# A change to a kernel

A Trainium2 kernel in raw Bass. Each change is traced through the code before it is run; then its result is given, and at the end why.

## The inputs

From the reference program:

~~~python
D_MODEL = 2048
BATCH = 1
SEQ = 512
DEPTH = 2
N_MIXERS = 2
N_A_LAYERS = (DEPTH + 1) // 2
N_B_LAYERS = DEPTH // 2
EPS = 1e-6
EXPAND = 2
CHUNK = 128
A_WIDTH = EXPAND * D_MODEL
A_GROUPS = 16
A_GROUP_DIM = A_WIDTH // A_GROUPS
B_HEAD_DIM = 128
B_HEADS = D_MODEL // B_HEAD_DIM
B_WIDTH = B_HEADS * B_HEAD_DIM
Q_BLOCK = 128
FORGET_BIAS_MEAN = 3.0
kernel_name = "hybrid_gmlp_fox_interleaved"
_drawn_inputs = setup_inputs
def setup_inputs(seed: int = 0) -> dict:
    key = jax.random.key(seed)
    ks = jax.random.split(key, 13)
    f32 = jnp.float32
    x = jax.random.normal(ks[0], (BATCH, SEQ, D_MODEL), f32)
    a_norm_g = 1.0 + 0.05 * jax.random.normal(ks[1], (N_A_LAYERS, D_MODEL), f32)
    a_w_in = jax.random.normal(ks[2], (N_A_LAYERS, D_MODEL, 3 * A_WIDTH), f32) * D_MODEL ** -0.5
    a_v_norm_g = 1.0 + 0.05 * jax.random.normal(ks[3], (N_A_LAYERS, A_WIDTH), f32)
    a_w_s = jax.random.normal(ks[4], (N_A_LAYERS, A_GROUPS, CHUNK, CHUNK), f32) * CHUNK ** -0.5
    a_b_s = 1.0 + 0.1 * jax.random.normal(ks[5], (N_A_LAYERS, A_GROUPS, CHUNK), f32)
    a_w_out = jax.random.normal(ks[6], (N_A_LAYERS, A_WIDTH, D_MODEL), f32) * A_WIDTH ** -0.5
    b_norm_g = 1.0 + 0.05 * jax.random.normal(ks[7], (N_B_LAYERS, D_MODEL), f32)
    b_w_in = jax.random.normal(ks[8], (N_B_LAYERS, D_MODEL, 4 * B_WIDTH + B_HEADS), f32) * D_MODEL ** -0.5
    b_f_bias = FORGET_BIAS_MEAN + 0.5 * jax.random.normal(ks[9], (N_B_LAYERS, B_HEADS), f32)
    b_q_norm_g = 1.0 + 0.05 * jax.random.normal(ks[10], (N_B_LAYERS, B_HEAD_DIM), f32)
    b_k_norm_g = 1.0 + 0.05 * jax.random.normal(ks[11], (N_B_LAYERS, B_HEAD_DIM), f32)
    b_w_out = jax.random.normal(ks[12], (N_B_LAYERS, B_WIDTH, D_MODEL), f32) * B_WIDTH ** -0.5
    return {"x": x, "a_norm_g": a_norm_g, "a_w_in": a_w_in, "a_v_norm_g": a_v_norm_g,
            "a_w_s": a_w_s, "a_b_s": a_b_s, "a_w_out": a_w_out,
            "b_norm_g": b_norm_g, "b_w_in": b_w_in, "b_f_bias": b_f_bias,
            "b_q_norm_g": b_q_norm_g, "b_k_norm_g": b_k_norm_g, "b_w_out": b_w_out}
def setup_inputs(seed=0):
    import zlib
    import numpy as np
    out = dict(_drawn_inputs(seed))
    spreads = {}
    factors = {'a_v_norm_g': 4.413, 'b_norm_g': 3.763, 'b_q_norm_g': 7.548, 'b_k_norm_g': 8.0}
    for name, (base, spread) in spreads.items():
        noise = np.random.default_rng([zlib.crc32(name.encode()), seed]).standard_normal(out[name].shape)
        drawn = base * np.exp(spread * noise) if base else spread * noise
        out[name] = __import__('jax').numpy.asarray(drawn.astype(out[name].dtype))
    for name, factor in factors.items():
        out[name] = (out[name] * factor).astype(out[name].dtype)
    return out
~~~

## The kernel

This version passes the check below. Parts that the changes do not touch are left out, as marked.

~~~python
from contextlib import ExitStack
import concourse.bass as bass
from concourse import mybir
F32 = mybir.dt.float32
F32R = mybir.dt.float32r
BF16 = mybir.dt.bfloat16
ACT = mybir.ActivationFunctionType
ALU = mybir.AluOpType
AX = mybir.AxisListType
ds = bass.ds
P = 128
EPS = 1e-6
def build_trunk(nc, x, a_norm_g, a_w_in, a_v_norm_g, a_w_s, a_b_s, a_w_out,
                b_norm_g, b_w_in, b_f_bias, b_q_norm_g, b_k_norm_g, b_w_out, out):
    SEQ, D = x.shape[1], x.shape[2]
    NT = SEQ // P
    KC = D // P
    AW = a_w_out.shape[1]
    G = a_w_s.shape[1]
    GD = AW // G
    H = b_f_bias.shape[1]
    HD = b_q_norm_g.shape[1]
    FB = 512
    NF = D // FB
    VB = AW // FB
    R = 4
    LEAD = R - 1
    X1 = FB // P
    OK = GD // P
    assert (NT, NF, GD, HD, OK, SEQ) == (4, 4, 256, P, 2, 512) and G == H == 16 == KC
    OT = NF * OK
    SCALE = float(HD) ** -0.5
    NEG = -1e30
    A0 = VB * KC
    AL = A0 + KC
    APAIR = 2 * (KC + OT)
    AE = AL + (G // 2 - 1) * APAIR
    B0 = AE + KC + 2 * OT
    BL = B0 + KC
    BPAIR = 2 * KC + OT
# ... lines 41 to 45 left out
    assert LAST == NF * 4
    assert A0 % R == AL % R == APAIR % R == AE % R == B0 % R == BPAIR % R == 0
# ... lines 48 to 51 left out
    a_out = a_w_out[0]
# ... lines 53 to 55 left out
    cum_dram = nc.dram_tensor("cum_rows", [H, SEQ], F32).ap()
    with ExitStack() as ctx:
        def sb(name, shape, dt=F32):
            return ctx.enter_context(nc.sbuf_tensor(name, shape, dt))
        def sem(name):
            return ctx.enter_context(nc.semaphore(name))
        acc = sb("acc", [P, NT, D])
        xh = sb("xh", [P, KC, SEQ], F32R)
        xl = sb("xl", [P, KC, SEQ], F32R)
        v_all = sb("v_all", [P, G * NT * GD])
# ... lines 66 to 73 stand in the diff
        ident = sb("ident", [P, P])
        ident_b = sb("ident_b", [P, P], BF16)
# ... lines 76 to 85 stand in the diff
        rstd = sb("rstd", [P, NT])
        hrstd = sb("hrstd", [P, NT])
        vsq = sb("vsq", [P, NT, VB])
        vms = sb("vms", [P, 2, NT])
        vrstd = sb("vrstd", [P, NT])
        qkss = sb("qkss", [P, NT, 2])
        qkms = sb("qkms", [P, NT, 2])
        qkr = sb("qkr", [P, NT, 2])
        nmax = sb("nmax", [P, NT])
# ... lines 95 to 101 stand in the diff
            at[0] += n
            return ap.rearrange(pattern, **sizes) if pattern else ap
        qk = part(NT * 2 * HD, "p (t s d) -> p t s d", t=NT, s=2)
        vn = part(NT * HD, "p (t d) -> p t d", t=NT)
        zb = part(NT * HD, "p (t d) -> p t d", t=NT)
        yb = part(NT * HD, "p (t d) -> p t d", t=NT)
        qT = part(SEQ)
        kT = part(SEQ)
# ... lines 110 to 112 left out
        cum_row = part(2 * SEQ, "p (b s) -> p b s", b=2)
# ... lines 114 to 117 left out
        rstd_row, f_lin, f_abs, f_min, f_log, f_one, cum_T = (part(SEQ)[0:H, :] for _ in range(7))
# ... lines 119 to 121 left out
        assert at[0] <= G * NT * GD
        y_last, y_last_lo = xh[:, KC - OK:, :], xl[:, KC - OK:, :]
        wf_hi, wf_lo = yh[:, 0, 0:KC * H], yl[:, 0, 0:KC * H]
        ps = [ctx.enter_context(nc.psum_tensor(f"ps{i}", [P, 4, 512], F32)) for i in range(2)]
        w_loaded = [sem(f"w_loaded{s}") for s in range(R)]
        hi_ready = sem("hi_ready")
        lo_ready = sem("lo_ready")
# ... lines 129 to 138 stand in the diff
        ssx_ready = sem("ssx_ready")
        msx_ready = sem("msx_ready")
        rstd_ready = sem("rstd_ready")
        hrstd_ready = sem("hrstd_ready")
        v_out = sem("v_out")
        vsq_ready = sem("vsq_ready")
# ... lines 145 to 151 stand in the diff
        ws_T_ready = sem("ws_T_ready")
# ... lines 153 to 159 stand in the diff
        y_ready = sem("y_ready")
        yT_psum = sem("yT_psum")
        yh_ready = sem("yh_ready")
        yl_ready = sem("yl_ready")
        sum_out = sem("sum_out")
# ... lines 165 to 205 left out
        def _(sp):
            def load(n, i, src, first=False):
                s = i % R
                if not first:
                    sp.wait_ge(lo_ready, n + (i - R + 1))
# ... lines 211 to 213 left out
                sp.dma_start(dst, src).then_inc(w_loaded[s], 16)
# ... lines 215 to 217 left out
            def a_block(n, off, g):
                for k in range(KC):
                    load(n, off + k, a_uz[k * P:(k + 1) * P, :, ds(g * GD, GD)])
# ... lines 221 to 239 left out
            with sp.Fori(0, G // 2 - 1) as j:
# ... lines 241 to 244 left out
                out_proj(n, 2 * KC + OT, a_out, j * (2 * GD) + GD)
            a_block(AE, 0, G - 1)
            out_proj(AE, KC, a_out, (G - 2) * GD)
            out_proj(AE, KC + OT, a_out, (G - 1) * GD)
# ... lines 249 to 257 left out
            for f, S, heads in LAST_BLOCKS:
                for h in heads:
                    load(BE, i, b_out[h * HD:(h + 1) * HD, f * FB:(f + 1) * FB])
                    i += 1
            for f in range(NF - 1):
                sp.wait_ge(bank_added, (NF + f + 1) * NT)
                sp.dma_start(out_t[:, :, f * FB:(f + 1) * FB],
                             acc[:, :, f * FB:(f + 1) * FB]).then_inc(out_stored, 16)
            for t in range(NT):
                sp.wait_ge(bank_added, (2 * NF - 1) * NT + t + 1)
                sp.dma_start(out_t[:, t, D - FB:D], acc[:, t, D - FB:D]).then_inc(out_stored, 16)
            sp.wait_ge(out_stored, 16 * (NF - 1 + NT))
        @block.gpsimd
        def _(pool):
            pool.memset(ident[:, :], 0.0).then_inc(const_ready, 1)
# ... lines 273 to 276 left out
            for m in (ident, ident_b):
# ... lines 278 to 281 left out
            def power(dst, src, n):
                return pool.tensor_tensor(dst, src, mhalf[:, 0:n], ALU.pow)
            pool.wait_ge(msx_ready, 1)
            power(rstd[:, :], msx[:, :], NT).then_inc(rstd_ready, 1)
# ... lines 286 to 296 stand in the diff
                pool.affine_select(out=ws_raw[:, s, :], in_=ws_raw[:, s, :], compare_op=ALU.is_ge,
                                   fill=0.0, base=0, pattern=[[-1, P]], channel_multiplier=1)\
# ... lines 299 to 312 stand in the diff
            pool.dma_start(fb_col[0:H, :], b_f_bias.rearrange("a h -> h a")).then_inc(gains_loaded, 16)
            pool.dma_start(wf_raw.rearrange("p (k h) -> p k h", h=H), b_f).then_inc(wf_loaded, 16)
            pool.memset(f_one, 1.0).then_inc(const_ready, 1)
            pool.wait_ge(msx_ready, 2)
            pool.wait_ge(hrstd_ready, 1)
            power(rstd[:, :], msx[:, :], NT).then_inc(rstd_ready, 1)
# ... lines 319 to 321 left out
            def load_cum(h, s, first=False):
                if not first:
                    pool.wait_ge(logits, (h - 1) * NT)
                pool.dma_start(cum_row[:, s, :], cum_dram[ds(h, 1), :].broadcast_to([P, SEQ]))\
# ... lines 326 to 329 left out
            load_cum(0, 0, first=True)
            load_cum(1, 1, first=True)
# ... lines 332 to 334 left out
                for s in range(2):
                    load_cum(j * 2 + s, s)
                    head_power(j * 2 + s)
        @block.scalar
# ... lines 339 to 346 stand in the diff
                s = i % R
                act.wait_ge(w_loaded[s], q * 16 + (i // R * 16 + 16))
                if not first:
                    act.wait_ge(tile_used, n + (i - R + 1))
                act.activation(w_hi[:, s, :], w_raw[:, s, :], ACT.Copy).then_inc(hi_ready, 1)
            def step(n, q, i):
                split(n, q, i + LEAD)
            def x_high(k, gain, done, S=1):
                act.wait_ge(xT_ready, done + k + 1)
                act.activation(xh[:, k, :], ps[S][:, k % 4, :], ACT.Copy,
                               scale=gain[:, k:k + 1]).then_inc(xh_ready, 1)
            def x_square(t, done):
# ... lines 359 to 365 stand in the diff
            split(0, 0, 2, first=True)
            for k in (2, 3):
                x_high(k, a_gain, 0)
            for k in range(KC):
                split(0, 0, k + LEAD, first=k + LEAD < R)
                if 4 <= k + 3 < KC:
                    x_high(k + 3, a_gain, 0)
# ... lines 373 to 377 left out
            def v_leave(n, i, S, b):
                act.wait_ge(tile_used, n + i)
                for t in range(NT):
                    act.activation(v[:, ds(b * 2, 2), t, :], ps[S][:, t, :].rearrange("p (g d) -> p g d", g=2),
                                   ACT.Gelu_apprx_tanh, scale=rstd[:, t:t + 1]).then_inc(v_out, 1)
# ... lines 383 to 389 stand in the diff
            for k in range(KC):
                step(KC, KC // R, k)
            v_leave(KC, KC, 1, 1)
            with act.Fori(1, VB // 2) as j:
                for e in range(2):
                    n, q = j * (2 * KC), j * (2 * KC // R)
# ... lines 396 to 431 stand in the diff
                out_steps(n, q, KC)
# ... lines 433 to 440 stand in the diff
                if k + 4 < KC:
                    x_high(k + 4, b_gain, KC)
                if k in (3, 5, 7, 9):
                    x_square((k - 3) // 2, NT)
                elif k == 10:
                    act.wait_ge(wf_loaded, 16)
                    act.activation(wf_hi, wf_raw, ACT.Copy).then_inc(wf_hi_ready, 1)
                elif k == 13:
# ... lines 449 to 451 left out
                    act.activation(f_abs, f_abs, ACT.Exp, scale=-1.0).then_inc(f_act, 1)
                    act.wait_ge(f_act, 2)
                    act.activation(f_abs, f_abs, ACT.Ln, bias=1.0).then_inc(f_act, 1)
            def head_leave(n, i, h, S):
                act.wait_ge(tile_used, n + i)
                act.wait_ge(yb_ready, h)
                for t in range(NT):
                    ins = act.activation(zb[:, t, :], ps[S][:, t, 3 * HD:4 * HD], ACT.Tanh,
                                         scale=hrstd[:, t:t + 1])
                ins.then_inc(tanh_b, 1)
                for t in range(NT):
                    ins = act.activation(vn[:, t, :], ps[S][:, t, 2 * HD:3 * HD], ACT.Copy,
                                         scale=rstd[:, t:t + 1])
                ins.then_inc(v_b, 1)
            def head_squares(h):
                act.wait_ge(qk_out, h + 1)
                act.wait_ge(probsT_psum, h)
                for t in range(NT):
                    for s in range(2):
                        ins = act.activation(probs[:, (2 * t + s) * P:(2 * t + s + 1) * P], qk[:, t, s, :],
                                             ACT.Square, scale=rstd[:, t:t + 1],
                                             accum_out=qkss[:, t, s:s + 1])
                ins.then_inc(qkss_ready, 1)
            def q_turned(h, O):
                act.wait_ge(qkT_psum, h * 2 + 1)
                act.activation(qT, ps[O][:, 0, :], ACT.Copy).then_inc(qT_ready, 1)
# ... lines 478 to 482 left out
                        .then_inc(probs_ready, 1)
            def probs_turned(h, O):
                act.wait_ge(probsT_psum, h + 1)
# ... lines 486 to 492 stand in the diff
                    step(n, q, off + k)
                    if k == 1:
                        head_squares(h - 1)
# ... lines 496 to 501 left out
                    elif k == 12:
                        y_turned(h - 1, 1 - S, hi)
                head_leave(n, off + KC, h, S)
            act.wait_ge(rstd_ready, 2)
            act.wait_ge(hrstd_ready, 2)
            head_leave(B0, KC, 0, 0)
            with act.Fori(0, H // 2 - 2) as j:
                n, q = j * BPAIR + BL, j * (BPAIR // R) + BL // R
                b_block(n, q, 0, j * 2 + 1, 1, yh[:, 0, :])
                b_block(n, q, KC, j * 2 + 2, 0, yh[:, 1, :])
                for i in range(OT):
                    step(n, q, 2 * KC + i)
            q = BE // R
            b_block(BE, q, 0, H - 3, 1, yh[:, 0, :])
            b_block(BE, q, KC, H - 2, 0, yh[:, 1, :])
            b_block(BE, q, 2 * KC, H - 1, 1, xh[:, 0, :])
            for i in range(LAST - LEAD):
# ... lines 519 to 527 left out
                elif i == 9:
                    y_turned(H - 1, 0, xh[:, 1, :])
        @block.tensor
        def _(pe):
            def tile(n, i, S, hi, lo, start, stop):
                s = i % R
                pe.wait_ge(lo_ready, n + (i + 1))
                for t in range(NT):
                    a, b = hi[:, t * P:(t + 1) * P], lo[:, t * P:(t + 1) * P]
                    pe.matmul(ps[S][:, t, :], a, w_hi[:, s, :], start=start, stop=False)
                    pe.matmul(ps[S][:, t, :], a, w_lo[:, s, :], start=False, stop=False)
                    mm = pe.matmul(ps[S][:, t, :], b, w_hi[:, s, :], start=False, stop=stop)
# ... lines 540 to 545 stand in the diff
                for t in range(NT):
                    mm = pe.transpose(ps[S][:, k % 4, t * P:(t + 1) * P],
                                      acc[:, t, k * P:(k + 1) * P], ident[:, :])
                mm.then_inc(xT_ready, 1)
            pe.wait_ge(const_ready, 7)
            pe.wait_ge(a_rows_loaded, 16)
            pe.transpose(ps[0][:, 0, 0:KC], a_rows[:, :], ident[0:KC, 0:KC]).then_inc(rows_T, 1)
# ... lines 553 to 561 stand in the diff
                for c in (2, 3) if k == 0 else (k + 3,):
                    if c < KC:
                        if c < X1:
# ... lines 565 to 568 left out
            for k in range(KC):
                in_tile(KC, k, k, 1)
            with pe.Fori(1, VB // 2) as j:
                for S in range(2):
                    pe.wait_ge(v_out, j * (2 * NT) + (S * NT - NT))
                    for k in range(KC):
                        in_tile(j * (2 * KC), S * KC + k, k, S)
# ... lines 576 to 607 stand in the diff
                for f in range(NF):
                    for gate in gates[f]:
                        pe.wait_ge(*gate)
                    for k in range(OK):
                        tile(n, off + f * OK + k, sets[f], hi[:, k, :], lo[:, k, :], k == 0, k == OK - 1)
                        if f * OK + k in inside:
                            inside[f * OK + k]()
            def a_out(n, off, g, S, count, leaves, inside={}, hi=yh, lo=yl):
                out_proj(n, off, [1 - S, S, 1 - S, S], hi, lo,
                         [[(yl_ready, count)],
                          [leaves],
                          [(sum_out, g * NF + 1)],
                          [(sum_out, g * NF + 2)]],
# ... lines 621 to 630 stand in the diff
                n = j * APAIR + AL
                for e in range(2):
                    g, S, off = j * 2 + (e + 1), 1 - e, e * (KC + OT)
                    a_block(n, off, g, S)
                    pe.wait_ge(mix_ready, g + 1)
                    a_out(n, off + KC, g, S, g, (block_out, g + 1))
# ... lines 637 to 650 stand in the diff
                pe.wait_ge(xl_ready, KC + max(k + 1, 4))
                in_tile(B0, k, k, 0)
                if k == 0:
                    pe.wait_ge(sum_out, S0)
                if k + 4 < KC:
                    turn_x(k + 4, KC)
                if k == 12:
                    pe.wait_ge(xl_ready, 2 * KC)
                    pe.wait_ge(rstd_ready, 2)
                    for t in range(NT):
                        mm = pe.transpose(ps[1][0:H, 1, t * P:(t + 1) * P],
                                          rstd[:, t:t + 1].broadcast_to([P, H]), ident[:, :])
                    mm.then_inc(rstdT_psum, 1)
                    pe.wait_ge(wf_lo_ready, 1)
                    for c in range(KC):
                        f_hi, f_lo = wf_hi[:, c * H:(c + 1) * H], wf_lo[:, c * H:(c + 1) * H]
                        o = ps[1][0:H, 0, :]
                        pe.matmul(o, f_hi, xh[:, c, :], start=(c == 0), stop=False)
                        pe.matmul(o, f_hi, xl[:, c, :], start=False, stop=False)
                        mm = pe.matmul(o, f_lo, xh[:, c, :], start=False, stop=(c == KC - 1))
                    mm.then_inc(f_psum, 1)
            pe.wait_ge(cumT_ready, 1)
            for t in range(NT):
                mm = pe.transpose(ps[1][:, 2, t * H:(t + 1) * H], cum_T[:, t * P:(t + 1) * P],
                                  ident[0:H, 0:H])
            mm.then_inc(cumc_psum, 1)
            def turn_qk(h, O):
                pe.wait_ge(heads_out, h + 1)
                pe.wait_ge(qk_normed, h + 1)
                for s in range(2):
                    for t in range(NT):
                        mm = pe.transpose(ps[O][:, s, t * P:(t + 1) * P], qk[:, t, s, :], ident[:, :])
                    mm.then_inc(qkT_psum, 1)
# ... lines 684 to 691 left out
            def turn_probs(h, O):
                pe.wait_ge(probs_ready, h * NT + NT)
                for b in range(NB):
                    mm = pe.transpose(ps[O][:, b // 4, b % 4 * P:(b % 4 + 1) * P],
                                      probs[:, b * P:(b + 1) * P], ident[:, :])
                mm.then_inc(probsT_psum, 1)
            def attend(h, O):
                pe.wait_ge(probsT_act, h + 1)
                pe.wait_ge(probsT_dve, h + 1)
                for i in range(NT):
                    for c in range(i + 1):
                        b = row_at[i] + c * P
                        mm = pe.matmul(ps[O][:, 3, i * P:(i + 1) * P], probs_T[:, b:b + P],
                                       vn[:, c, :], start=(c == 0), stop=(c == i))
                mm.then_inc(attended, 1)
            def turn_yb(h, O):
                pe.wait_ge(yb_ready, h + 1)
                for t in range(NT):
                    mm = pe.transpose(ps[O][:, 0, t * P:(t + 1) * P], yb[:, t, :], ident[:, :])
                mm.then_inc(yT_psum, 1)
            def b_block(n, off, h, S, added=None):
                for k in range(KC):
                    in_tile(n, off + k, k, S)
                    if k == 3 and added is not None:
                        pe.wait_ge(sum_out, added)
# ... lines 717 to 727 left out
            with pe.Fori(0, H // 2 - 2) as j:
                n = j * BPAIR + BL
                pe.wait_ge(sum_out, j * NF + (S0 - 1))
                b_block(n, 0, j * 2 + 1, 1, added=j * NF + S0)
                pe.wait_ge(yl_ready, j * 2 + (G + 1))
# ... lines 733 to 739 left out
            pe.wait_ge(sum_out, S1 - 1)
            b_block(BE, 0, H - 3, 1, added=S1)
            pe.wait_ge(yl_ready, G + H - 3)
            b_block(BE, KC, H - 2, 0)
            pe.wait_ge(yl_ready, G + H - 2)
# ... lines 745 to 747 left out
            for b, (f, S, heads) in enumerate(LAST_BLOCKS):
                if b == 0:
                    pe.wait_ge(yl_ready, G + H - 1)
# ... lines 751 to 753 left out
                for h in heads:
                    if h == H - 1:
                        pe.wait_ge(yl_ready, G + H)
                    s, n = (3 * KC + i) % R, BE + 3 * KC + i
                    pe.wait_ge(lo_ready, n + 1)
                    hi, lo, c = y_of[h]
                    for t in range(NT):
                        if h == heads[0] and before is not None:
                            pe.wait_ge(bank_added, before * NT + t + 1)
                        a, d = hi[:, c, t * P:(t + 1) * P], lo[:, c, t * P:(t + 1) * P]
                        pe.matmul(ps[S][:, t, :], a, w_hi[:, s, :], start=(h == heads[0]), stop=False)
                        pe.matmul(ps[S][:, t, :], a, w_lo[:, s, :], start=False, stop=False)
                        mm = pe.matmul(ps[S][:, t, :], d, w_hi[:, s, :], start=False,
                                       stop=(h == heads[-1]))
                        if h == heads[-1] and t < NT - 1:
                            mm.then_inc(bank_done, 1)
                    mm.then_inc(tile_used, 1)
# ... lines 771 to 783 left out
        def _(dve):
            def split(n, i):
                s = i % R
                dve.wait_ge(hi_ready, n + (i + 1))
                dve.tensor_tensor(w_lo[:, s, :], w_raw[:, s, :], w_hi[:, s, :].bitcast(F32),
                                  ALU.subtract).then_inc(lo_ready, 1)
            def step(n, i):
                split(n, i + LEAD)
            def x_low(k, gain, done, S=1):
                dve.wait_ge(xh_ready, done + k + 1)
                dve.scalar_tensor_tensor(xl[:, k, :], ps[S][:, k % 4, :], gain[:, k:k + 1],
                                         xh[:, k, :].bitcast(F32), ALU.mult, ALU.subtract)\
                    .then_inc(xl_ready, 1)
            def x_stats(layer):
                dve.wait_ge(ssx_ready, (layer + 1) * NT)
                dve.tensor_scalar(msx[:, :], ssx[:, :], 1.0 / D, EPS, ALU.mult, ALU.add)\
                    .then_inc(msx_ready, 1)
# ... lines 801 to 812 stand in the diff
            for k in (2, 3):
                x_low(k, a_gain, 0)
            for k in range(KC):
                step(0, k)
                if 4 <= k + 3 < KC:
                    x_low(k + 3, a_gain, 0)
            x_stats(0)
            for k in range(KC):
                step(KC, k)
# ... lines 822 to 872 stand in the diff
                    o = acc[:, 2 * b:2 * b + 2, f * FB:(f + 1) * FB]
                    ins = dve.tensor_tensor(o, ps[S][:, 2 * b:2 * b + 2, :], o, ALU.add)
                ins.then_inc(sum_out, 1)
# ... lines 876 to 883 stand in the diff
                step(A0, k)
                if k == 1:
                    dve.wait_ge(vsq_ready, NT * VB)
                    dve.tensor_reduce(vms[:, 0, :], vsq[:, :, :], AX.X, ALU.add).then_inc(vms_ready, 1)
                    dve.wait_ge(vms_ready, 1)
                    dve.tensor_scalar(vms[:, 1, :], vms[:, 0, :], 1.0 / AW, EPS, ALU.mult, ALU.add)\
# ... lines 890 to 912 stand in the diff
                    x_low(k + 4, b_gain, KC)
                if k == 10:
                    dve.wait_ge(wf_hi_ready, 1)
                    dve.tensor_tensor(wf_lo, wf_raw, wf_hi.bitcast(F32), ALU.subtract)\
                        .then_inc(wf_lo_ready, 1)
                elif k == 11:
                    x_stats(1)
                    dve.wait_ge(gains_loaded, 48)
                    dve.tensor_scalar(qg_row, qg_row, SCALE, None, ALU.mult).then_inc(gains_ready, 1)
                elif k == 13:
# ... lines 923 to 926 left out
                    dve.tensor_tensor(f_lin, ps[1][0:H, 0, :], rstd_row, ALU.mult).then_inc(f_step, 1)
                    dve.wait_ge(f_step, 2)
                    dve.tensor_scalar(f_min, f_lin, fb_col[0:H, :], 0.0, ALU.add, ALU.min)\
                        .then_inc(f_step, 1)
                elif k == 14:
# ... lines 932 to 936 left out
                    dve.tensor_tensor_scan(cum_T, f_one, f_log, 0.0, ALU.mult, ALU.add)\
# ... lines 938 to 943 left out
            def head_leave(n, i, h, S):
                dve.wait_ge(tile_used, n + i)
# ... lines 946 to 949 left out
                dve.scalar_tensor_tensor(zb[:, :, :], zb[:, :, :], 1.0, ps[S][:, :, 3 * HD:4 * HD],
                                         ALU.add, ALU.mult).then_inc(heads_out, 1)
# ... lines 952 to 955 left out
            def head_norm(h):
                dve.wait_ge(qkr_ready, h + 1)
                for s in range(2):
                    ins = dve.tensor_tensor(qkr[:, :, s], qkr[:, :, s], rstd[:, :], ALU.mult)
                ins.then_inc(qkr_scaled, 1)
                dve.wait_ge(qkr_scaled, h + 1)
                for t in range(NT):
                    for s, g in ((0, qg_row), (1, kg_row)):
                        ins = dve.scalar_tensor_tensor(qk[:, t, s, :], qk[:, t, s, :], qkr[:, t, s:s + 1], g,
                                                       ALU.mult, ALU.mult)
                ins.then_inc(qk_normed, 1)
# ... lines 967 to 969 left out
            def row_logits(h, i, O, s):
                dve.wait_ge(scores, h * NT + (i + 1))
                p = probs[:, row_at[i]:row_at[i + 1]]
                dve.scalar_tensor_tensor(p, ps[O][:, i, 0:(i + 1) * P],
                                         cum_col[:, i, ds(h, 1)], cum_row[:, s, 0:(i + 1) * P],
                                         ALU.add, ALU.subtract).then_inc(logits, 1)
                dve.wait_ge(logits, h * NT + (i + 1))
                dve.tensor_reduce(nmax[:, i:i + 1], p, AX.X, ALU.max, negate=True).then_inc(nmax_ready, 1)
            def probs_turned(h, O):
# ... lines 979 to 984 left out
                dve.tensor_tensor(rinv[:, :], rsum[:, :], hrstd[:, :], ALU.mult).then_inc(rinv_ready, 1)
            def gate_head(h, O):
                dve.wait_ge(attended, h + 1)
                dve.wait_ge(rinv_ready, h * 2 + 2)
                for i in range(NT):
                    ins = dve.scalar_tensor_tensor(yb[:, i, :], ps[O][:, 3, i * P:(i + 1) * P],
                                                   rinv[:, i:i + 1], zb[:, i, :], ALU.mult, ALU.mult)
                ins.then_inc(yb_ready, 1)
            def y_turned(h, O, hi, lo):
                dve.wait_ge(yh_ready, h + (G + 1))
                dve.tensor_tensor(lo, ps[O][:, 0, :], hi.bitcast(F32), ALU.subtract).then_inc(yl_ready, 1)
            def b_block(n, off, h, S, s, loads, hi, lo):
                for k in range(KC):
# ... lines 998 to 1004 left out
                    elif k == 5:
                        dve.wait_ge(cum_loaded[s], loads)
# ... lines 1007 to 1031 left out
            def add_last(b, f, S, tiles):
                for t in range(NT):
                    if t < NT - 1:
                        dve.wait_ge(bank_done, b * (NT - 1) + t + 1)
                    else:
                        dve.wait_ge(tile_used, BE + 3 * KC + tiles)
                    o = acc[:, t, f * FB:(f + 1) * FB]
                    dve.tensor_tensor(o, ps[S][:, t, :], o, ALU.add).then_inc(bank_added, 1)
# ... lines 1040 to 1081 left out
~~~

## The check

Each version is built for the chip and then run in the instruction-level simulator with its race detector on. The run must end, and the outputs must be finite and agree with the reference within bounds. A version can fail by a data race, a semaphore race, a deadlock, NaN or inf, wrong values, a read of memory that it has not written, or a refusal by the build. The simulator fills memory that was never written with NaN and refuses most reads of bytes that still belong to an earlier tile.

## Change 1, to the kernel above

~~~diff
--- before.py
+++ after.py
@@ -66,8 +66,9 @@
         v = v_all[:, :].rearrange("p (g c d) -> p g c d", g=G, c=NT)
         yh = sb("yh", [P, OK, SEQ], F32R)
         yl = sb("yl", [P, OK, SEQ], F32R)
-        ug = sb("ug", [P, NT, GD])
-        zz = sb("zz", [P, NT, GD])
+        ug = sb("ug", [P, OK, SEQ])
+        zz = sb("zz", [P, OK, SEQ])
+        ug_v, zz_v = (m[:, :, :].rearrange("p b (c d) -> p (b c) d", d=GD) for m in (ug, zz))
         w_raw = sb("w_raw", [P, R, FB])
         w_hi = sb("w_hi", [P, R, FB], F32R)
         w_lo = sb("w_lo", [P, R, FB], F32R)
@@ -76,10 +77,13 @@
         mask_b = sb("mask_b", [P, P], BF16)
         ws_raw = sb("ws_raw", [P, 2, P])
         ws_T = sb("ws_T", [P, P])
-        vg_row = sb("vg_row", [P, 2, GD])
+        vg_row = sb("vg_row", [P, GD])
+        bs_row = sb("bs_row", [P, P])
+        rstd_bc = sb("rstd_bc", [P, SEQ])
         a_rows = sb("a_rows", [KC, P])
-        rows = sb("rows", [KC + G, P])
-        cols = sb("cols", [P, 2 * KC + G])
+        b_rows = sb("b_rows", [KC, P])
+        a_gain = sb("a_gain", [P, KC])
+        b_gain = sb("b_gain", [P, KC])
         mhalf = sb("mhalf", [P, 2 * NT])
         ssx = sb("ssx", [P, NT])
         msx = sb("msx", [P, NT])
@@ -95,7 +99,6 @@
         first_use = sb("first_use", [P, 1])
         rsum = sb("rsum", [P, NT])
         rinv = sb("rinv", [P, NT])
-        a_gain, b_gain, b_s_cols = cols[:, 0:KC], cols[:, KC:2 * KC], cols[:, 2 * KC:]
         at = [0]
         def part(n, pattern=None, **sizes):
             ap = v_all[:, at[0]:at[0] + n]
@@ -129,10 +132,10 @@
         tile_used = sem("tile_used")
         x_loaded = [sem(f"x_loaded{c}") for c in range(X1 + NF - 1)]
         a_rows_loaded = sem("a_rows_loaded")
-        rows_loaded = sem("rows_loaded")
+        b_rows_loaded = sem("b_rows_loaded")
         const_ready = sem("const_ready")
         rows_T = sem("rows_T")
-        cols_ready = sem("cols_ready")
+        gain_ready = sem("gain_ready")
         xT_ready = sem("xT_ready")
         xh_ready = sem("xh_ready")
         xl_ready = sem("xl_ready")
@@ -145,7 +148,10 @@
         vms_ready = sem("vms_ready")
         vrstd_ready = sem("vrstd_ready")
         ws_loaded = [sem("ws_loaded0"), sem("ws_loaded1")]
-        vg_loaded = [sem("vg_loaded0"), sem("vg_loaded1")]
+        vg_loaded = sem("vg_loaded")
+        bs_loaded = sem("bs_loaded")
+        bc_psum = sem("bc_psum")
+        bc_ready = sem("bc_ready")
         mask_turn = sem("mask_turn")
         ws_masked = sem("ws_masked")
         ws_T_psum = sem("ws_T_psum")
@@ -153,7 +159,9 @@
         v_normed = sem("v_normed")
         mixed = sem("mixed")
         mix_ready = sem("mix_ready")
-        u_ready = sem("u_ready")
+        z_scaled = sem("z_scaled")
+        u_scaled = sem("u_scaled")
+        gelu_ready = sem("gelu_ready")
         tanh_ready = sem("tanh_ready")
         block_out = sem("block_out")
         gate_step = sem("gate_step")
@@ -286,11 +294,17 @@
             def load_group(g, s, first=False):
                 if not first:
                     pool.wait_ge(ws_T_psum, g - 1)
-                    pool.wait_ge(v_normed, g - 1)
                 pool.dma_start(ws_raw[:, s, :], a_w_s[0, ds(g, 1)].rearrange("a t s -> t (a s)"))\
                     .then_inc(ws_loaded[s], 16)
-                pool.dma_start(vg_row[:, s, :], a_v_norm_g[0:1, ds(g * GD, GD)].broadcast_to([P, GD]))\
-                    .then_inc(vg_loaded[s], 16)
+            def load_rows(g, first=False):
+                if not first:
+                    pool.wait_ge(v_normed, g)
+                pool.dma_start(vg_row[:, :], a_v_norm_g[0:1, ds(g * GD, GD)].broadcast_to([P, GD]))\
+                    .then_inc(vg_loaded, 16)
+                if not first:
+                    pool.wait_ge(mix_ready, g)
+                pool.dma_start(bs_row[:, :], a_b_s[0, ds(g, 1)].broadcast_to([P, P]))\
+                    .then_inc(bs_loaded, 16)
             def mask_group(g, s, count):
                 pool.wait_ge(ws_loaded[s], count)
                 pool.sem_inc(mask_turn, 1)
@@ -299,14 +313,17 @@
                     .then_inc(ws_masked, 1)
             load_group(0, 0, first=True)
             load_group(1, 1, first=True)
+            load_rows(0, first=True)
             mask_group(0, 0, 16)
             pool.wait_ge(vms_ready, 2)
             power(vrstd[:, :], vms[:, 1, :], NT).then_inc(vrstd_ready, 1)
             mask_group(1, 1, 16)
+            load_rows(1)
             with pool.Fori(1, G // 2) as j:
                 for s in range(2):
                     load_group(j * 2 + s, s)
                     mask_group(j * 2 + s, s, j * 16 + 16)
+                    load_rows(j * 2 + s)
             pool.wait_ge(y_ready, G)
             pool.dma_start(qg_row, b_q_norm_g[0:1, :].broadcast_to([P, HD])).then_inc(gains_loaded, 16)
             pool.dma_start(kg_row, b_k_norm_g[0:1, :].broadcast_to([P, HD])).then_inc(gains_loaded, 16)
@@ -339,8 +356,8 @@
         def _(act):
             act.dma_start(a_rows[:, :], a_norm_g[0].rearrange("(k p) -> k p", p=P))\
                 .then_inc(a_rows_loaded, 16)
-            for r, src in ((0, b_norm_g[0].rearrange("(k p) -> k p", p=P)), (KC, a_b_s[0])):
-                act.dma_start(rows[r:r + src.shape[0], :], src).then_inc(rows_loaded, 16)
+            act.dma_start(b_rows[:, :], b_norm_g[0].rearrange("(k p) -> k p", p=P))\
+                .then_inc(b_rows_loaded, 16)
             act.wait_ge(const_ready, 4)
             act.activation(first_use[:, :], mhalf[:, 0:1], ACT.Copy)
             def split(n, q, i, first=False):
@@ -359,7 +376,7 @@
                 act.activation(junk, acc[:, t, :], ACT.Square, accum_out=ssx[:, t:t + 1])\
                     .then_inc(ssx_ready, 1)
                 act.wait_ge(ssx_ready, done + t + 1)
-            act.wait_ge(cols_ready, 1)
+            act.wait_ge(gain_ready, 1)
             for k in range(2):
                 x_high(k, a_gain, 0)
                 split(0, 0, k, first=True)
@@ -383,7 +400,7 @@
                 act.wait_ge(vsq_ready, b * NT)
                 for t in range(NT):
                     act.wait_ge(v_out, b * NT + (t + 1))
-                    act.activation((ug, zz)[t // 2][:, t % 2 * 2:t % 2 * 2 + 2, :], v[:, ds(b * 2, 2), t, :],
+                    act.activation((ug_v, zz_v)[t // 2][:, t % 2 * 2:t % 2 * 2 + 2, :], v[:, ds(b * 2, 2), t, :],
                                    ACT.Square, accum_out=vsq[:, t, ds(b, 1)]).then_inc(vsq_ready, 1)
             act.wait_ge(rstd_ready, 1)
             v_leave(0, KC, 0, 0)
@@ -396,36 +413,29 @@
                     for k in range(KC):
                         step(n, q, e * KC + k)
                     v_leave(n, (e + 1) * KC, e, j * 2 + e)
-            act.wait_ge(hrstd_ready, 1)
-            def leave(n, i, g, S):
-                act.wait_ge(tile_used, n + i)
-                act.wait_ge(y_ready, g)
-                act.wait_ge(yT_psum, g)
-                for t in range(NT):
-                    ins = act.activation(ug[:, t, :], ps[S][:, t, 0:GD], ACT.Gelu_apprx_tanh,
-                                         scale=rstd[:, t:t + 1])
-                ins.then_inc(u_ready, 1)
-                for t in range(NT):
-                    ins = act.activation(zz[:, t, :], ps[S][:, t, GD:2 * GD], ACT.Tanh,
-                                         scale=hrstd[:, t:t + 1])
-                ins.then_inc(tanh_ready, 1)
-            def y_high(O, count, hi=yh):
-                act.wait_ge(yT_psum, count)
-                act.activation(hi[:, :, :], ps[O][:, 0:OK, :], ACT.Copy).then_inc(yh_ready, 1)
+            def leave(g, S):
+                act.wait_ge(z_scaled, g + 1)
+                act.activation(ps[S][:, OK:, :], zz[:, :, :], ACT.Tanh, scale=0.5).then_inc(tanh_ready, 1)
+                act.wait_ge(u_scaled, g + 1)
+                act.activation(ug[:, :, :], ug[:, :, :], ACT.Gelu_apprx_tanh).then_inc(gelu_ready, 1)
+            def y_high(count, hi=yh):
+                act.wait_ge(y_ready, count)
+                act.activation(hi[:, :, :], ug[:, :, :], ACT.Copy).then_inc(yh_ready, 1)
             def a_block(n, q, off, g, S):
                 for k in range(KC):
                     step(n, q, off + k)
                     if k == 2:
-                        y_high(1 - S, g)
-                leave(n, off + KC, g, S)
+                        act.wait_ge(tile_used, n + off)
+                        y_high(g)
+                leave(g, S)
             def out_steps(n, q, off, inside=None):
                 for i in range(OT):
                     step(n, q, off + i)
-                    if i == OT - 2 and inside:
-                        inside()
+                    if inside and i == inside[0]:
+                        inside[1]()
             for k in range(KC):
                 step(A0, A0 // R, k)
-            leave(A0, KC, 0, 0)
+            leave(0, 0)
             with act.Fori(0, G // 2 - 1) as j:
                 n, q = j * APAIR + AL, j * (APAIR // R) + AL // R
                 a_block(n, q, 0, j * 2 + 1, 1)
@@ -433,8 +443,8 @@
                 a_block(n, q, KC + OT, j * 2 + 2, 0)
                 out_steps(n, q, 2 * KC + OT)
             a_block(AE, AE // R, 0, G - 1, 1)
-            out_steps(AE, AE // R, KC, lambda: y_high(0, G, y_last))
-            out_steps(AE, AE // R, KC + OT, lambda: [x_high(k, b_gain, KC, 0) for k in range(4)])
+            out_steps(AE, AE // R, KC, (4, lambda: y_high(G, y_last)))
+            out_steps(AE, AE // R, KC + OT, (OT - 2, lambda: [x_high(k, b_gain, KC, 0) for k in range(4)]))
             act.wait_ge(y_ready, G)
             for k in range(KC):
                 step(B0, B0 // R, k)
@@ -486,7 +496,7 @@
                 act.activation(probs_T[:, 0:8 * P].rearrange("p (b c) -> p b c", b=2),
                                ps[O][:, 0:2, :], ACT.Copy).then_inc(probsT_act, 1)
             def y_turned(h, O, hi):
-                act.wait_ge(yT_psum, h + (G + 1))
+                act.wait_ge(yT_psum, h + 1)
                 act.activation(hi, ps[O][:, 0, :], ACT.Copy).then_inc(yh_ready, 1)
             def b_block(n, q, off, h, S, hi):
                 for k in range(KC):
@@ -540,6 +550,15 @@
                 mm.then_inc(tile_used, 1)
             def in_tile(n, i, k, S):
                 tile(n, i, S, xh[:, k, :], xl[:, k, :], k == 0, k == KC - 1)
+            def in_tile_fm(n, i, k, S):
+                s = i % R
+                pe.wait_ge(lo_ready, n + (i + 1))
+                for f in range(FB // P):
+                    a, b = w_hi[:, s, f * P:(f + 1) * P], w_lo[:, s, f * P:(f + 1) * P]
+                    pe.matmul(ps[S][:, f, :], a, xh[:, k, :], start=(k == 0), stop=False)
+                    pe.matmul(ps[S][:, f, :], a, xl[:, k, :], start=False, stop=False)
+                    mm = pe.matmul(ps[S][:, f, :], b, xh[:, k, :], start=False, stop=(k == KC - 1))
+                mm.then_inc(tile_used, 1)
             def turn_x(k, done, S=1):
                 if k >= 4:
                     pe.wait_ge(xl_ready, done + k - 3)
@@ -553,9 +572,9 @@
             for k in range(2):
                 pe.wait_ge(x_loaded[k], 16)
                 turn_x(k, 0)
-            pe.wait_ge(rows_loaded, 32)
-            pe.transpose(ps[0][:, 1, 0:KC + G], rows[:, :], ident[0:KC + G, 0:KC + G]).then_inc(rows_T, 1)
-            pe.wait_ge(cols_ready, 2)
+            pe.wait_ge(b_rows_loaded, 16)
+            pe.transpose(ps[0][:, 1, 0:KC], b_rows[:, :], ident[0:KC, 0:KC]).then_inc(rows_T, 1)
+            pe.wait_ge(gain_ready, 2)
             for k in range(KC):
                 pe.wait_ge(xl_ready, k + 1)
                 in_tile(0, k, k, 0)
@@ -576,32 +595,24 @@
             def turn_ws(g, s, O):
                 pe.wait_ge(ws_masked, g + 1)
                 pe.transpose(ps[O][:, 3, 0:P], ws_raw[:, s, :], ident[:, :]).then_inc(ws_T_psum, 1)
-            def turn_y(O, count):
-                pe.wait_ge(y_ready, count)
-                for c in range(OK):
-                    for t in range(NT):
-                        mm = pe.transpose(ps[O][:, c, t * P:(t + 1) * P],
-                                          ug[:, t, c * P:(c + 1) * P], ident[:, :])
-                mm.then_inc(yT_psum, 1)
             def mix(g, O):
                 pe.wait_ge(ws_T_ready, g + 1)
                 pe.wait_ge(v_normed, g + 1)
-                for c in range(2):
-                    mm = pe.matmul(ps[O][:, 2 + c, :], ws_T[:, :],
-                                   v[:, ds(g, 1), 2 * c:2 * c + 2, :].rearrange("p g c d -> p (g c d)"),
-                                   start=True, stop=True)
+                for f in range(OK):
+                    for c in range(NT):
+                        mm = pe.matmul(ps[O][:, 2 + f, c * P:(c + 1) * P], zz_v[:, c, f * P:(f + 1) * P],
+                                       ws_T[:, :], start=True, stop=True)
                 mm.then_inc(mixed, 1)
             def a_block(n, off, g, S):
                 O = 1 - S
                 pe.wait_ge(sum_out, g * NF - 1)
                 pe.wait_ge(mix_ready, g)
                 for k in range(KC):
-                    in_tile(n, off + k, k, S)
+                    in_tile_fm(n, off + k, k, S)
                     if k == 3:
                         pe.wait_ge(sum_out, g * NF)
                         pe.wait_ge(block_out, g)
                         turn_ws(g, S, O)
-                        turn_y(O, g)
                     elif k == 8:
                         mix(g, O)
             def out_proj(n, off, sets, hi, lo, gates, inside={}):
@@ -621,10 +632,14 @@
                          inside)
             pe.wait_ge(v_out, NT * (VB - 1))
             for k in range(KC):
-                in_tile(A0, k, k, 0)
+                in_tile_fm(A0, k, k, 0)
                 if k == 3:
                     pe.wait_ge(v_out, NT * VB)
                     turn_ws(0, 0, 1)
+                    for t in range(NT):
+                        mm = pe.transpose(ps[1][:, 0, t * P:(t + 1) * P],
+                                          rstd[:, t:t + 1].broadcast_to([P, P]), ident[:, :])
+                    mm.then_inc(bc_psum, 1)
                 elif k == 8:
                     mix(0, 1)
             with pe.Fori(0, G // 2 - 1) as j:
@@ -637,14 +652,11 @@
             g = G - 1
             a_block(AE, 0, g, 1)
             pe.wait_ge(mix_ready, g + 1)
-            def turn_last_y():
-                pe.wait_ge(sum_out, g * NF + 3)
-                turn_y(0, G)
             def turn_first_x():
                 pe.wait_ge(sum_out, G * NF + 3)
                 for k in range(4):
                     turn_x(k, KC, 0)
-            a_out(AE, KC, g, 1, g, (block_out, g + 1), {OT - 2: turn_last_y})
+            a_out(AE, KC, g, 1, g, (block_out, g + 1))
             a_out(AE, KC + OT, G, 1, G, (sum_out, g * NF + 4), {OT - 2: turn_first_x}, y_last, y_last_lo)
             S0 = NF * (G + 1)
             for k in range(KC):
@@ -801,12 +813,12 @@
                 dve.wait_ge(rstd_ready, layer + 1)
                 dve.tensor_scalar(hrstd[:, :], rstd[:, :], 0.5, None, ALU.mult).then_inc(hrstd_ready, 1)
             dve.wait_ge(rows_T, 1)
-            dve.tensor_copy(a_gain, ps[0][:, 0, 0:KC]).then_inc(cols_ready, 1)
-            dve.wait_ge(cols_ready, 1)
+            dve.tensor_copy(a_gain[:, :], ps[0][:, 0, 0:KC]).then_inc(gain_ready, 1)
+            dve.wait_ge(gain_ready, 1)
             x_low(0, a_gain, 0)
             split(0, 0)
             dve.wait_ge(rows_T, 2)
-            dve.tensor_copy(cols[:, KC:], ps[0][:, 1, 0:KC + G]).then_inc(cols_ready, 1)
+            dve.tensor_copy(b_gain[:, :], ps[0][:, 1, 0:KC]).then_inc(gain_ready, 1)
             x_low(1, a_gain, 0)
             split(0, 1)
             split(0, 2)
@@ -822,51 +834,55 @@
             with dve.Fori(1, VB // 2) as j:
                 for k in range(2 * KC):
                     step(j * (2 * KC), k)
-            def v_norm(g, s, count):
-                dve.wait_ge(vg_loaded[s], count)
+            def v_norm(g):
+                dve.wait_ge(vg_loaded, g * 16 + 16)
                 for c in range(NT):
-                    a = v[:, ds(g, 1), c, :].rearrange("p g d -> p (g d)")
-                    ins = dve.scalar_tensor_tensor(a, a, vrstd[:, c:c + 1], vg_row[:, s, :],
-                                                   ALU.mult, ALU.mult)
+                    ins = dve.scalar_tensor_tensor(zz_v[:, c, :], v[:, ds(g, 1), c, :].rearrange("p g d -> p (g d)"),
+                                                   vrstd[:, c:c + 1], vg_row[:, :], ALU.mult, ALU.mult)
                 ins.then_inc(v_normed, 1)
             def ws_leave(g, O):
                 dve.wait_ge(ws_T_psum, g + 1)
                 dve.tensor_copy(ws_T[:, :], ps[O][:, 3, 0:P]).then_inc(ws_T_ready, 1)
             def mix_leave(g, O):
                 dve.wait_ge(mixed, g + 1)
-                dve.tensor_scalar(v[:, ds(g, 1), :, :].rearrange("p g c d -> p (g c d)"),
-                                  ps[O][:, 2:4, :].rearrange("p b c -> p (b c)"),
-                                  b_s_cols[:, ds(g, 1)], None, ALU.add).then_inc(mix_ready, 1)
-            def y_low(O, count, hi=yh, lo=yl):
+                dve.wait_ge(bs_loaded, g * 16 + 16)
+                dve.tensor_tensor(v[:, ds(g, 1), :, :].rearrange("p g c (h t) -> p (g c h) t", t=P),
+                                  ps[O][:, 2:4, :].rearrange("p b (c t) -> p (b c) t", t=P),
+                                  bs_row[:, :].unsqueeze(1).broadcast_to([P, OK * NT, P]), ALU.add)\
+                    .then_inc(mix_ready, 1)
+            def y_low(count, hi=yh, lo=yl):
                 dve.wait_ge(yh_ready, count)
-                dve.tensor_tensor(lo[:, :, :], ps[O][:, 0:OK, :], hi[:, :, :].bitcast(F32),
+                dve.tensor_tensor(lo[:, :, :], ug[:, :, :], hi[:, :, :].bitcast(F32),
                                   ALU.subtract).then_inc(yl_ready, 1)
-            def leave(g, S):
-                dve.wait_ge(u_ready, g + 1)
+            def leave(n, i, g, S):
+                factors = rstd_bc[:, :].unsqueeze(1).broadcast_to([P, OK, SEQ])
+                dve.wait_ge(tile_used, n + i)
+                dve.tensor_tensor(zz[:, :, :], ps[S][:, OK:, :], factors, ALU.mult).then_inc(z_scaled, 1)
+                dve.tensor_tensor(ug[:, :, :], ps[S][:, 0:OK, :], factors, ALU.mult).then_inc(u_scaled, 1)
+                dve.wait_ge(tanh_ready, g + 1)
+                dve.scalar_tensor_tensor(zz[:, :, :], ps[S][:, OK:, :], 1.0, zz[:, :, :],
+                                         ALU.add, ALU.mult).then_inc(block_out, 1)
+                dve.wait_ge(gelu_ready, g + 1)
                 dve.wait_ge(mix_ready, g + 1)
                 dve.tensor_tensor(ug[:, :, :], ug[:, :, :],
-                                  v[:, ds(g, 1), :, :].rearrange("p g c d -> p (g c) d"), ALU.mult)\
-                    .then_inc(gate_step, 1)
-                dve.wait_ge(tanh_ready, g + 1)
-                dve.scalar_tensor_tensor(zz[:, :, :], zz[:, :, :], 1.0, ps[S][:, :, GD:2 * GD],
-                                         ALU.add, ALU.mult).then_inc(block_out, 1)
+                                  v[:, ds(g, 1), :, :].rearrange("p g (b c) d -> p (g b) (c d)", b=OK),
+                                  ALU.mult).then_inc(gate_step, 1)
                 dve.wait_ge(gate_step, g + 1)
                 dve.wait_ge(block_out, g + 1)
-                for t in range(NT):
-                    ins = dve.scalar_tensor_tensor(ug[:, t, :], ug[:, t, :], hrstd[:, t:t + 1], zz[:, t, :],
-                                                   ALU.mult, ALU.mult)
-                ins.then_inc(y_ready, 1)
-            def a_block(n, off, g, S, loads):
+                dve.scalar_tensor_tensor(ug[:, :, :], ug[:, :, :], 0.5, zz[:, :, :],
+                                         ALU.mult, ALU.mult).then_inc(y_ready, 1)
+            def a_block(n, off, g, S):
                 for k in range(KC):
                     step(n, off + k)
                     if k == 0:
-                        v_norm(g, S, loads)
+                        dve.wait_ge(y_ready, g)
+                        v_norm(g)
                     elif k == 2:
                         ws_leave(g, 1 - S)
-                        y_low(1 - S, g)
+                        y_low(g)
                     elif k == 7:
                         mix_leave(g, 1 - S)
-                leave(g, S)
+                leave(n, off + KC, g, S)
             def add_out(n, i, f, S):
                 dve.wait_ge(tile_used, n + i)
                 for b in range(2):
@@ -876,8 +892,8 @@
             def out_steps(n, off, sets, inside=None):
                 for i in range(OT):
                     step(n, off + i)
-                    if i == OT - 2 and inside:
-                        inside()
+                    if inside and i == inside[0]:
+                        inside[1]()
                     if i % OK == OK - 1:
                         add_out(n, off + i + 1, i // OK, sets[i // OK])
             for k in range(KC):
@@ -890,23 +906,26 @@
                         .then_inc(vms_ready, 1)
                 elif k == 2:
                     ws_leave(0, 1)
+                    dve.wait_ge(bc_psum, 1)
+                    dve.tensor_copy(rstd_bc[:, :], ps[1][:, 0, :]).then_inc(bc_ready, 1)
                 elif k == 4:
                     dve.wait_ge(vrstd_ready, 1)
-                    v_norm(0, 0, 16)
+                    v_norm(0)
                 elif k == 7:
                     dve.wait_ge(v_out, NT * VB)
                     dve.tensor_copy(vms[:, 0, :], vrstd[:, :]).then_inc(sum_out, NF)
                     mix_leave(0, 1)
-            leave(0, 0)
+            dve.wait_ge(bc_ready, 1)
+            leave(A0, KC, 0, 0)
             with dve.Fori(0, G // 2 - 1) as j:
                 n = j * APAIR + AL
-                a_block(n, 0, j * 2 + 1, 1, j * 16 + 16)
+                a_block(n, 0, j * 2 + 1, 1)
                 out_steps(n, KC, [0, 1, 0, 1])
-                a_block(n, KC + OT, j * 2 + 2, 0, j * 16 + 32)
+                a_block(n, KC + OT, j * 2 + 2, 0)
                 out_steps(n, 2 * KC + OT, [1, 0, 1, 0])
-            a_block(AE, 0, G - 1, 1, 8 * G)
-            out_steps(AE, KC, [0, 1, 0, 1], lambda: y_low(0, G, y_last, y_last_lo))
-            out_steps(AE, KC + OT, [0, 1, 0, 1], lambda: [x_low(k, b_gain, KC, 0) for k in range(4)])
+            a_block(AE, 0, G - 1, 1)
+            out_steps(AE, KC, [0, 1, 0, 1], (4, lambda: y_low(G, y_last, y_last_lo)))
+            out_steps(AE, KC + OT, [0, 1, 0, 1], (OT - 2, lambda: [x_low(k, b_gain, KC, 0) for k in range(4)]))
             for k in range(KC):
                 step(B0, k)
                 if k + 4 < KC:
~~~

### Trace

1. Hunks in order.
- `ug`, `zz` become `[P, OK, SEQ]`, same bytes, with `ug_v`/`zz_v` as `[P,4,256]` views.
- `vg_row` is halved. `bs_row`, `rstd_bc`, `b_rows`, `a_gain`, `b_gain` are new; `rows`, `cols` go.
- Semaphores: `vg_loaded` becomes single; `bs_loaded`, `bc_psum`, `bc_ready`, `z_scaled`, `u_scaled`, `gelu_ready` are added; `u_ready` goes.
- Pool: `load_rows` is split from `load_group`.
- ACT: `leave` writes tanh into `ps[S][:, OK:, :]`; `y_high` reads `ug`; `y_turned` waits on `yT_psum` at h + 1.
- PE: `in_tile_fm` is added, `mix` is turned over, `turn_y` goes, and rstd is broadcast into `ps[1]` bank 0.
- DVE: `v_norm` writes `zz_v`; `mix_leave`, `y_low`, `leave` are rewritten.

2. Space, since `rstd_bc` adds 2048 bytes. acc, xh, xl: 3 × 32768; v_all 65536; sum 163840. yh, yl, ug, zz: 16384, giving 180224. w_raw, w_hi, w_lo: 24576, giving 204800. ident 512, ident_b 256, mask_b 256, ws_raw 1024, ws_T 512: 207360. vg_row 1024, bs_row 512, rstd_bc 2048, a_rows 512, b_rows 512, two gains 128: 212096. The small ones (mhalf 32, ssx and msx 32, rstd and hrstd 32, vsq 128, vms 32, vrstd 16, qkss, qkms and qkr 96, nmax 16, first_use 4, rsum and rinv 32) add 420, giving 212516. The Trainium skill's SBUF page gives 224 KiB minus 16 KiB of scratch, about 208 KiB. A few hundred bytes remain; rounding each small tensor to 32 bytes gives 212672, still inside. Coarser rounding, or an `sb` call in an unprinted line, could upset it; nothing printed shows one.

3. Layout. `in_tile_fm` uses `w_hi[:, s, f*P:(f+1)*P]` as stationary and `xh[:, k, :]` as moving, so bank f holds 128 features × 512 positions. Weight columns come as u (256) then z (256): banks 0,1 are u, and `ps[S][:, OK:, :]` is z. Each bank starts at k == 0 and stops at k == 15, one group per bank.

4. Mix. `zz_v[:, c, f*P:(f+1)*P]` is [s, feature] and `ws_T` is [s, t], so the output is [feature, t] at column c*P of bank 2+f. Does `start=True` four times in one bank hurt? It clears bits, not data, and none of the four is accumulated onto later. `mix_leave` stores eight blocks of 128 in order f, c, t; `leave` reads `"p (g b) (c d)"`, offset b*512 onward: the same order. The bias varies with t, and `bs_row` is one row of t on every partition, which agrees.

5. Values. The transpose of broadcast rstd gives `rstd_bc[:, t*P+p] = rstd[p, t]`. DVE forms z·r, ACT tanh(0.5·z·r), DVE (tanh+1)·z·r, and the final 0.5 gives silu. u·r goes through gelu at scale 1. The arithmetic is preserved.

6. `rstd_bc` start. PE transposes after `pe.wait_ge(v_out, NT * VB)`; ACT waited `rstd_ready` 1 before any `v_out`, so rstd is written and `ps[1]` is free. Can DVE hang at k == 2 on `bc_psum`? It has split index 5 by then, so `lo_ready` is past the A0+4 that tile 3 needs, and PE reaches the transposes. Next writer of `ps[1]` bank 0 is block 1, held by `pe.wait_ge(mix_ready, g)` with g = 1, a later DVE instruction than the copy. `dve.wait_ge(bc_ready, 1)` covers the first read.

7. `zz` in three roles. Square junk: `v_norm(0)` at k == 4 waits `vrstd_ready`, which follows `vsq_ready` NT*VB. Block g: `dve.wait_ge(y_ready, g)` precedes `v_norm`, so the old gate is consumed. PE reads it in `mix`; `mix_leave` waits `mixed` g+1 before `leave` overwrites it.

8. `leave` with S banks 0..3. DVE reads z, then u in banks 0,1 while ACT writes banks 2,3 after `z_scaled`: distinct banks. DVE rereads 2,3 after `tanh_ready`. One PSUM input each time. PE touches `ps[S]` next at f = 1 (after group 0, in `turn_ws` of block 1), gated by `block_out` at g + 1, which comes after the u read in DVE order. The in-place zz and ug read-after-writes are ordered through ACT's `tanh_ready` and `gelu_ready`; `gate_step`, `block_out` and `mix_ready` are waited explicitly.

9. `ug` and yh. Does the next u overwrite a value still being read? ACT's `y_high(g)` waits `y_ready` g; DVE's `y_low(g)` waits `yh_ready` g and runs at k == 2, before that block's `leave`. yh is free of the earlier projection by `act.wait_ge(tile_used, n + off)`, already implied by split off+5, which waited off+2. That closes both sides.

10. Last y. At out_steps i == 4 ACT has split AE+KC+7, having waited tile_used AE+KC+4, so all reads of xh chunks 14,15 by block 15 are done. PE reads them after `yl_ready` G. Counts: 15 `y_high` in blocks 1..15 plus one, 16 = G; layer B's `h + (G + 1)` on `yh_ready` holds. `yT_psum` now starts at 0 in layer B, matching `h + 1`. Unprinted lines with `yT_psum` cannot be seen.

11. Pool. `load_rows(1)` waits `v_normed` 1, then `mix_ready` 1; both come from group 0, which needs only loads already issued. Trip j=1: `load_group(2)` waits `ws_T_psum` 1, mask, then `load_rows(2)` waits `v_normed` 2 and `mix_ready` 2 from block 1, whose rows and ws were loaded already. Last: `load_rows(15)` waits 15, from block 14. Each load follows a reader that waited the full earlier count (`g * 16 + 16`), so never two DMAs in flight on one count. No cycle.

12. Removed waits. `hrstd_ready` 1 on ACT: layer 0's hrstd has no printed reader. The PE waits in `turn_y` guarded only its own transposes. Pool rewrites rstd after `y_ready` G, past PE's reads.

13. Gains. `gain_ready` reaches 1, then 2; PE waits 2 before in_tile overwrites `ps[0]`. `b_rows_loaded` 16 matches one DMA.

14. Weighing. No fault follows from the printed lines. The riskiest access is ACT's tanh write into `ps[S]` banks 2,3, closed by `z_scaled` before it and `block_out` before PE returns. The thin space margin is the main remaining doubt. The forecast is a pass.

Verdict before the run: it passes the check (chance of passing: 83 in 100).

### Result

The version failed with a data race.

~~~text
PsumBankConflict: PSUM bank conflict (core 0): PE WRITE(ps0) and the earlier DVE READ(ps0) both use PSUM bank 0, partitions 0-31, and nothing orders them: the earlier instruction is DVE instruction #838 and engine PE is only synchronized with DVE instructions through #837.
Prior Instruction I-8656 : DVE TensorTensor wait:S[tile_used]>=502 out=[dt.float32@acc_set+1024:[[8192, 128], [2048, 2], [1, 512]]] in=[dt.float32@ps0_set:[[2048, 128], [1, 1024]], dt.float32@acc_set+1024:[[8192, 128], [2048, 2], [1, 512]]] op=AluOpType.add 
Current Instruction I-5663 :  PE Matmult wait:S[lo_ready]>=505 out=[dt.float32@ps0_set:[[2048, 128], [1, 512]]] in=[dt.float32r@w_hi_set:[[2048, 128], [1, 512]], dt.float32r@xh_set+7168:[[8192, 128], [1, 128]]] start_tensor_calc=True stop_tensor_calc=False tile_size=(128, 128) tile_position=(0, 0) 
~~~

## Trying a fix

PE's write of `ps0` bank 0 is not ordered after DVE #838. The DVE instruction waits for `tile_used` 502 = AE + KC + 6 (AE = 480) and adds at column 1024: `add_out` f = 2 of group 14's projection. PE waits for `lo_ready` 505 and reads `xh` + 7168, chunk 14: tile 504, the first of group 15's projection. DVE raises `lo_ready` 505 in `step` i = 5, just before that add, and `yl_ready` G at i = 4. The change removed `turn_last_y` with `pe.wait_ge(sum_out, g * NF + 3)`, which also protected this write. The repair can restore that wait after the first projection and before the second. The loop needs no such line: `a_block` still waits for `sum_out` g * NF - 1 and g * NF.

~~~diff
--- before.py
+++ after.py
@@ -658,4 +658,5 @@
                     turn_x(k, KC, 0)
             a_out(AE, KC, g, 1, g, (block_out, g + 1))
+            pe.wait_ge(sum_out, g * NF + 3)
             a_out(AE, KC + OT, G, 1, G, (sum_out, g * NF + 4), {OT - 2: turn_first_x}, y_last, y_last_lo)
             S0 = NF * (G + 1)
~~~

`sum_out` starts at 4, groups 0 to 13 bring it to 60, and group 14's f = 2 add makes it 63 = g * NF + 3, so tile 504 follows both reads of `ps0`. The f = 1 gate at 64 already covers `ps1`. The add needs only `tile_used` 502, issued before the new wait, so no cycle forms. No space is added. The remaining risk is a second fault in layer B that this one hid, behind lines left out. Chance of passing: 87 in 100.

The patched version passed the check.

The pass confirms that the restored order clears the race and that the check finds no second fault; the patched version was not run on a chip. The new wait holds tile 504 until both instructions of the f = 2 add are done, since `sum_out` counts them together. "The add needs only `tile_used` 502" is false: DVE's earlier `step` and `y_low` also wait, for `hi_ready` 505 and `yh_ready` G, but those need at most `tile_used` 501, so no cycle forms.

## Why change 1 failed

The rule, from the Trainium skill's PSUM page and the message: two engines that use one bank and quadrant must be ordered, and a signal such as `yl_ready`, which says that the operands are ready, gives that order only if it is raised after the bank's read. Before the change, `turn_last_y` waited at OT - 2, so PE order carried that wait to the next projection. The old place of `y_low` gave the same order: at OT - 2 DVE raised `yl_ready` G after the f = 2 add, and the move to i == 4 put it before. The change thus took away both orders.

A chip may be harmed: that page describes an error and wrong reads, and the sums could be overwritten. The add can start once tile 501 is done, and tiles 502 and 503 come before tile 504, so a chip may escape (not run).

The trace in hindsight. Step 12 is where the removed wait was missed: "The PE waits in `turn_y` guarded only its own transposes" does not cover all the removed PE waits. It named `turn_y` and passed over `turn_last_y`, whose wait also held the later PE writes to `ps[0]`. The step did not ask who uses that set next.

Step 10 checked the moved last y only for the `xh` reads, the `yl_ready` G wait and the `yh_ready` and `yT_psum` counts. It did not ask which bank read the old place of `yl_ready` G had followed. No step visited the first bank write of the second `a_out`. Step 14's "No fault follows from the printed lines" is therefore false. Printed code showed it: the gate list `[[(yl_ready, count)], ...` for f = 0, `y_low` moved to i == 4, and in `out_steps` the `step` that comes before `add_out`.

Step 8's account of the `ps[S]` gates concerns the earlier hand-over and holds, but did not reach this one.

To carry over. When a removed helper contained a semaphore wait, list the later accesses that relied on it, on the same engine and on those it signals; when an increment moves earlier, list what its waiters had been ordered after. For a PSUM bank that is reused, check that the first write is ordered after the previous drain, for example by the drain's own count or by the count of a later compute instruction on the same engine.
